# A change to a kernel

A Trainium2 kernel in raw Bass. Each change is traced through the code before it is run; then its result is given, and at the end why.

## The inputs

From the reference program:

~~~python
D_MODEL = 2048
BATCH = 1
SEQ = 512
DEPTH = 2
CHUNK = 64
N_MEM = 256
N_EVEN = (DEPTH + 1) // 2
N_ODD = DEPTH // 2
EPS = 1e-6
A_HEADS = 8
A_HEAD_DIM = 128
A_WIDTH = A_HEADS * A_HEAD_DIM
A_CONV = 4
B_HEADS = 8
B_QK_DIM = 64
B_QK_WIDTH = B_HEADS * 2 * B_QK_DIM
B_V_DIM = 2 * B_QK_DIM
B_WIDTH = B_HEADS * B_V_DIM
Q_BLOCK = 128
ROPE_THETA = 10000.0
C_WIDTH = D_MODEL
C_CONV = 3
M_HEADS = 4
M_HEAD_DIM = 128
M_WIDTH = M_HEADS * M_HEAD_DIM
AB_SIZES = (3 * A_WIDTH, A_WIDTH, A_HEADS, A_HEADS, B_QK_WIDTH, B_QK_WIDTH, B_WIDTH, B_WIDTH)
AB_IN = 4 * A_WIDTH + 2 * A_HEADS + 2 * B_QK_WIDTH + 2 * B_WIDTH
AB_OUT = A_WIDTH + B_WIDTH
kernel_name = 'hybrid_gdn_diffattn_shortconv_trunk'
_drawn_inputs = setup_inputs
def setup_inputs(seed: int = 0) -> dict:
    key = jax.random.key(seed)
    ks = jax.random.split(key, 22)
    f32 = jnp.float32
    def normal(k, shape, scale):
        return jax.random.normal(k, shape, f32) * scale
    def gain(k, shape):
        return 1.0 + normal(k, shape, 0.05)
    dt = jnp.exp(jax.random.uniform(ks[10], (N_EVEN, A_HEADS), f32, math.log(1e-3), math.log(1e-1)))
    return {
        'x': normal(ks[0], (BATCH, SEQ, D_MODEL), 1.0),
        'mem': normal(ks[1], (BATCH, N_MEM, D_MODEL), 1.0),
        'norm_pre': gain(ks[2], (DEPTH, D_MODEL)),
        'norm_post': gain(ks[3], (DEPTH, D_MODEL)),
        'xattn_norm_pre': gain(ks[4], (DEPTH, D_MODEL)),
        'xattn_norm_post': gain(ks[5], (DEPTH, D_MODEL)),
        'mem_norm': gain(ks[6], (DEPTH, D_MODEL)),
        'ab_w_in': normal(ks[7], (N_EVEN, D_MODEL, AB_IN), D_MODEL ** -0.5),
        'a_conv': normal(ks[8], (N_EVEN, A_CONV, 3 * A_WIDTH), A_CONV ** -0.5),
        'a_A_log': jnp.log(jax.random.uniform(ks[9], (N_EVEN, A_HEADS), f32, 1.0, 16.0)),
        'a_dt_bias': jnp.log(jnp.expm1(dt)),
        'a_out_norm': gain(ks[11], (N_EVEN, A_HEAD_DIM)),
        'b_lambda': normal(ks[12], (N_EVEN, 4, B_QK_DIM), 0.1),
        'b_out_norm': gain(ks[13], (N_EVEN, B_V_DIM)),
        'ab_w_out': normal(ks[14], (N_EVEN, AB_OUT, D_MODEL), AB_OUT ** -0.5),
        'c_w_in': normal(ks[15], (N_ODD, D_MODEL, 4 * C_WIDTH), D_MODEL ** -0.5),
        'c_conv': normal(ks[16], (N_ODD, C_CONV, C_WIDTH), C_CONV ** -0.5),
        'c_w_out': normal(ks[17], (N_ODD, C_WIDTH, D_MODEL), C_WIDTH ** -0.5),
        'm_w_q': normal(ks[18], (DEPTH, D_MODEL, 2 * M_WIDTH), D_MODEL ** -0.5),
        'm_w_kv': normal(ks[19], (DEPTH, D_MODEL, 2 * M_WIDTH), D_MODEL ** -0.5),
        'm_w_o': normal(ks[20], (DEPTH, M_WIDTH, D_MODEL), M_WIDTH ** -0.5),
    }
def setup_inputs(seed=0):
    import zlib
    import numpy as np
    out = dict(_drawn_inputs(seed))
    spreads = {}
    factors = {}
    for name, (base, spread) in spreads.items():
        noise = np.random.default_rng([zlib.crc32(name.encode()), seed]).standard_normal(out[name].shape)
        drawn = base * np.exp(spread * noise) if base else spread * noise
        out[name] = jnp.asarray(drawn.astype(out[name].dtype))
    for name, factor in factors.items():
        out[name] = (out[name] * factor).astype(out[name].dtype)
    return out
~~~

## The kernel

This version passes the check below. Parts that the changes do not touch are left out, as marked.

~~~python
import concourse.bass as bass
import concourse.mybir as mybir
import math
from contextlib import ExitStack
import numpy as np
F32, F32R = mybir.dt.float32, mybir.dt.float32r
ALU, ACT, AX = mybir.AluOpType, mybir.ActivationFunctionType, mybir.AxisListType
P = 128
T, D, MEM = 512, 2048, 256
KT = D // P
TT = T // P
EPS = 1e-6
HEADS, HD = 8, 128
QK = 64
MH = 4
CH = 64
LAM_INIT = 0.8 - 0.6 * math.exp(0.0)
AB_B = 4 * 1024 + 2 * HEADS
RAW_SLOTS, SPLIT_SLOTS = 4, 4
CW = 4 * 256
NEG = -1e30
BASE = 16
LEVELS = (16, 32)
AB_ITERS = 8
C_AB, P_AB = 0, 0
C_KV, P_KV = C_AB + 16 * AB_ITERS, P_AB + 4 * AB_ITERS
C_OUT0, P_OUT0 = C_KV + 32, P_KV + 8
C_Q0, P_Q0 = C_OUT0 + 32, P_OUT0 + 8
C_O0, P_O0 = C_Q0 + 16, P_Q0 + 4
C_C, P_C = C_O0 + 8, P_O0 + 8
C_OUT1, P_OUT1 = C_C + 128, P_C + 32
C_Q1, P_Q1 = C_OUT1 + 32, P_OUT1 + 8
C_O1, P_O1 = C_Q1 + 16, P_Q1 + 4
# ... lines 34 to 42 left out
PARAM = {}
# ... lines 44 to 55 left out
    def did(self, name=None):
        self.n += 1
        if name is not None:
            self.book[name] = self.n
        self.book["/"] = max(self.book.get("/", 0), self.n)
        return self.sem, 1
    def __call__(self, name, i=0):
        return self.sem, i * self.book.get("/", 0) + self.book.get(name, 1)
    def last(self):
        return self.sem, self.i * self.book.get("/", 0) + self.n
# ... lines 66 to 72 left out
def weighted(names, first, last, weights):
    at_, total = [0.0], sum(weights.get(n, weights.get(n[0], 1.0)) for n in names[:-1])
# ... lines 75 to 77 left out
def placed(names, first, places):
    at_ = [first]
    for n in names[:-1]:
        at_.append(at_[-1] + places.get(n, places.get(n[0])))
    assert at_[-1] < 64, at_
    return at_
D_PLACES = {"tr": 5, "dk": 6, "qb": 2, "vb": 2, "e1": 3, "e2": 8, "e5": 2, "p": 1, "y4": 3, "y5": 2, "uw": 2,
            "r": 1, "s0": 2, "s2": 2, "s4": 2, "s6": 2, "s": 1, "s7": 4}
B_REPLY = {"vt": 1.2, "a": 0.8, "a00": 2.0, "a10": 2.0, "b": 1.2, "b03": 1.8, "b13": 1.8, "f": 0.6}
D_SLOTS, B_SLOTS = placed(D_HOPS, 1, D_PLACES), weighted(B_HOPS, 18, 63, B_REPLY)
C_PLACES = {"s0": 5, "t": 0, "s": 2, "o": 2, "t3": 2}
C_SLOTS = placed(C_HOPS, 42, C_PLACES)
LAST_UNITS = ([(f, t) for f in (0, 1) for t in range(TT)] + [(f, t) for f in (2, 3) for t in (0, 1)]
# ... lines 91 to 100 stand in the diff
    return HEADS + 2 * (it - 4) + n if like >= 4 else 2 * it + n
START_SPLITS = {(0, 0): 0, (0, 1): 1, (1, 1): 2, (1, 3): 3, (2, 1): 4, (2, 3): 5, (3, 1): 6, (3, 3): 7}
def start_chunk(c):
    return (c % 2, 4 * (c // 2)) if c < 8 else (c // 4, 4 * (c % 4))
def opening_chunk(c):
# ... lines 106 to 108 left out
def hops_at(names, slots, lo, hi):
    return [n for n, s in zip(names, slots) if lo <= s < hi]
def build(nc, books, dram):
    ctx = ExitStack()
    with ctx:
        sb = lambda name, width, dt=F32: ctx.enter_context(nc.sbuf_tensor(name, [P, width], dt))
        sem = lambda name: ctx.enter_context(nc.semaphore(name))
        steps = lambda name: Steps(sem(name), books.setdefault(name, {}))
        X = sb("residual", KT * T)
        H_hi, H_lo = sb("input_hi", KT * T, F32R), sb("input_lo", KT * T, F32R)
        raw = sb("weights_raw", RAW_SLOTS * CW)
        w_hi, w_lo = sb("weights_hi", SPLIT_SLOTS * CW, F32R), sb("weights_lo", SPLIT_SLOTS * CW, F32R)
# ... lines 121 to 127 left out
        acc = [ctx.enter_context(nc.psum_tensor(f"acc{n}", [P, T], F32)) for n in range(4)]
        m01 = ctx.enter_context(nc.psum_tensor("m01", [P, 2, T], F32))
        m23 = ctx.enter_context(nc.psum_tensor("m23", [P, 2, T], F32))
        M = [m01[:, 0, :], m01[:, 1, :], m23[:, 0, :], m23[:, 1, :]]
        c_ = lambda name: const[:, CONST[name][0]:CONST[name][1]]
        p_ = lambda name: par[:, PARAM[name][0]:PARAM[name][1]]
        pcol = lambda name, k: par[:, bass.ds(PARAM[name][0] + k, 1)]
# ... lines 135 to 141 left out
        stat, powed, minus_half = cols(8), cols(8), cols(8)
# ... lines 143 to 176 left out
        v_feat = wk(2 * MEM)
        mem_sum, mem_part = v_feat[:, 0:MEM], v_feat[:, MEM:2 * MEM]
        kv_at = work_w - 4 * MH * MEM
        assert wk.end <= kv_at
        mk, mv = wk(2 * MH * MEM, kv_at), wk(2 * MH * MEM)
# ... lines 182 to 188 stand in the diff
        token_y = lambda f, t: Y[:, t * D + f * T:t * D + (f + 1) * T]
        token_x = lambda f, t: X.rearrange("p (k n) -> p k n", n=T)[:, 4 * f:4 * f + 4, t * P:(t + 1) * P]
        square_sums = beta[:, 0:4 * TT]
        uu, cu, cv, bb = cq[:, 0:2 * T], cq[:, 2 * T:4 * T], cz[:, 0:2 * T], cz[:, 2 * T:4 * T]
        bank = lambda pair, n, width=T: acc[2 * (pair % 2) + n][:, 0:width]
        head2 = lambda t: t.rearrange("p (h n) -> p h n", h=2)
# ... lines 195 to 203 left out
        xt = lambda k: X[:, bass.ds(k * T, T)]
        yt = lambda k: Y[:, bass.ds(k * T, T)]
# ... lines 206 to 213 left out
        hi_ready, lo_ready, chunk_used = sem("hi_ready"), sem("lo_ready"), sem("chunk_used")
        acc_free = sem("acc_free")
        blocks_out, blocks_in, inverse_out, inverse_in = (sem(n) for n in ("blocks_out", "blocks_in", "inverse_out", "inverse_in"))
        const_set = sem("const_set")
        SM, SA, SV, SG = steps("start_mm"), steps("start_act"), steps("start_vec"), steps("start_pool")
        EA, EV = steps("evac_act"), steps("evac_vec")
        GM, GA, GV, GG = steps("delta_mm"), steps("delta_act"), steps("delta_vec"), steps("delta_pool")
        BM, BA, BV, BG = steps("attn_mm"), steps("attn_act"), steps("attn_vec"), steps("attn_pool")
        MM, MA, MV, MG = steps("mem_mm"), steps("mem_act"), steps("mem_vec"), steps("mem_pool")
        OA, OG = steps("outproj_act"), steps("outproj_pool")
        ZA, ZV = steps("split_act"), steps("split_vec")
        NM, NA, NV, NG = steps("norm_mm"), steps("norm_act"), steps("norm_vec"), steps("norm_pool")
# ... lines 226 to 232 left out
        def _(sp):
# ... lines 234 to 312 left out
            def cross_loads(l):
                for c in range(16):
                    j, kt0 = opening_chunk(c)
# ... lines 316 to 339 left out
        def _(act):
            is_split = set()
            def split(g, n=0):
                if isinstance(n, int):
                    g, n = g + 16 * n, 0
                    if g >= CHUNKS or g in is_split:
                        return
                    is_split.add(g)
                c, s = g % RAW_SLOTS, g % SPLIT_SLOTS
                act.wait_ge(raw_in[c], 16 * (g // RAW_SLOTS + 1) + 16 * (16 // RAW_SLOTS) * n)
                if g >= SPLIT_SLOTS:
                    act.wait_ge(chunk_used, 16 * n + g - SPLIT_SLOTS + 1)
                act.activation(w_hi[:, s * CW:(s + 1) * CW], raw[:, c * CW:(c + 1) * CW], ACT.Copy)\
                    .then_inc(hi_ready, 1)
# ... lines 354 to 440 left out
            def attn(name, i):
# ... lines 442 to 455 left out
                elif name[0] == "a":
# ... lines 457 to 461 left out
                    if t < TT:
                        n = (t + 1) * P
                        act.wait_ge(*BV(f"nm{h}{t}", i))
                        for m in range(2):
                            act.activation(prob[:, m * T:m * T + n], M[m][:, 0:n], ACT.Exp, bias=nmx[:, m:m + 1],
                                           scale=QK ** -0.5, accum_out=ssum[:, m:m + 1])\
# ... lines 468 to 482 left out
            def tanh_conv(it, sec, n):
# ... lines 484 to 486 left out
                act.activation(tanh_t[:, n * T:(n + 1) * T], (qc, kc, vc)[sec][:, n * T:(n + 1) * T], ACT.Tanh,
                               scale=0.5).then_inc(*EA.did(f"t{sec}{n}"))
# ... lines 489 to 567 left out
            def take_values(q):
                l, j, pair = q // 4, q % 4, P_KV + q
                act.wait_ge(chunk_used, done_at(pair))
                act.wait_ge(acc_free, 2 * pair)
                act.wait_ge(*MG("pow"))
                for m in range(2):
                    v0 = (l * 2 + m) * MH * HD + 256 * (j - 2)
                    act.activation(mv[:, v0:v0 + 256], bank(pair, m, 256), ACT.Copy, scale=t2[:, m:m + 1])\
                        .then_inc(acc_free, 1)
            for c in range(32):
# ... lines 578 to 583 left out
                    attn("begin_k" if c else "begin", 3)
                for name in hops_at(B_HOPS, B_SLOTS, 2 * c, 2 * c + 2):
                    attn(name, 3)
                if c >= 24:
                    split_input(0, xt, C_OUT0, c - 24, c - 23)
# ... lines 589 to 621 stand in the diff
                    for h in (2 * n, 2 * n + 1):
                        act.wait_ge(acc_free, 2 * (P_Q[l] + 2 + n) + h % 2 + 1)
                        act.activation(zt(h), cz[:, h * T:(h + 1) * T], ACT.Tanh, scale=0.5).then_inc(*CA.did(f"zt{h}"))
                def outputs(n):
                    act.wait_ge(chunk_used, LAYERS_Q[l] + 13)
                    for h in (2 * n, 2 * n + 1):
                        act.wait_ge(*CV(f"y{h}", l))
                        act.activation(H_hi[:, h * T:(h + 1) * T], cq[:, h * T:(h + 1) * T], ACT.Copy)\
                            .then_inc(*CA.did(f"hi{h}"))
# ... lines 631 to 678 left out
            split_input(1, yt, C_OUT1, 12)
            out_phase(2, C_OUT1, P_OUT1, 4)
            norm(2)
            cross(1)
            def last_projection():
                for u, (f, t) in enumerate(LAST_UNITS):
                    if u in (0, 4, 8):
                        for c in (u // 2 + 2, u // 2 + 3):
                            split(C_O1 + c)
                    act.wait_ge(*FM(f"u{u}"))
# ... lines 689 to 695 stand in the diff
                        act.activation(xt(k), M[k % 4], ACT.Copy).then_inc(*FA.did(f"x{k}"))
            last_projection()
        @block.tensor
        def _(pe):
            def rows(out, col, n):
                for t in range(n):
                    last = pe.matmul(out(t), col(t).broadcast_to([P, P]), ident, start=True, stop=True)
                return last
            def chunk(g, pair, kt0, last_kt, width=T, hi=None, lo=None, ready=None, between=None, n=0):
                if isinstance(n, int):
                    g, pair, n = g + 16 * n, pair + 4 * n, 0
                s = g % SPLIT_SLOTS
                hi = hi or (lambda k: H_hi[:, k * T:(k + 1) * T])
                lo = lo or (lambda k: H_lo[:, k * T:(k + 1) * T])
                pe.wait_ge(lo_ready, 16 * n + g + 1)
                if kt0 == 0 and pair >= 2:
                    pe.wait_ge(acc_free, 2 * (pair - 1) + 8 * n)
                for k in range(4):
                    kt = kt0 + k
                    if ready is not None:
                        pe.wait_ge(*ready(kt))
                    for j in range(2):
                        o = s * CW + k * 256 + j * P
                        out = acc[2 * (pair % 2) + j][:, 0:width]
                        pe.matmul(out, w_hi[:, o:o + P], hi(kt), start=kt == 0, stop=False)
                        pe.matmul(out, w_hi[:, o:o + P], lo(kt), start=False, stop=False)
                        last = pe.matmul(out, w_lo[:, o:o + P], hi(kt), start=False, stop=kt == last_kt)
                    if k == 3:
                        last.then_inc(chunk_used, 1)
                    if between is not None:
                        between(k)
# ... lines 727 to 756 left out
            def delta(name, i):
# ... lines 758 to 807 left out
                elif name[0] == "r":
# ... lines 809 to 814 left out
                    for h in range(2):
                        at_ = (h * TT * 2 + c) * P
# ... lines 817 to 877 left out
            def ab_round(it, like):
                hop, i = (delta, it - 1) if like <= 4 else (attn, it - 5)
                names, slots = (D_HOPS, D_SLOTS) if like <= 4 else (B_HOPS, B_SLOTS)
                for c in range(16):
# ... lines 882 to 891 left out
                    j, kt0 = start_chunk(c) if like == 0 else (c // 4, 4 * (c % 4))
                    chunk(C_AB + 16 * like + c, P_AB + 4 * like + j, kt0, KT - 1, between=between,
                          ready=(lambda kt: SV(f"lo{kt}")) if like == 0 and c < 8 and c % 2 == 0 else None, n=it - like)
# ... lines 895 to 899 left out
            def value_chunk(g, pair, kt0, l, between):
# ... lines 901 to 904 left out
                for k in range(4):
                    kt = kt0 + k
# ... lines 907 to 916 left out
            def mem_rms(c, k):
                if (c, k) == (2, 2):
# ... lines 919 to 922 left out
                    last.then_inc(*MM.did("ss"))
                elif (c, k) == (3, 2):
                    pe.wait_ge(*MG("pow"))
                    rows(lambda m: acc[3][:, m * P:(m + 1) * P], lambda m: t2[:, m:m + 1], 2).then_inc(*MM.did("rows"))
            for c in range(32):
# ... lines 928 to 934 left out
                    pe.wait_ge(*MV("rms"))
                if c % 16 >= 8:
                    value_chunk(C_KV + c, P_KV + c // 4, 4 * (c % 4), l, between)
                    continue
# ... lines 939 to 969 stand in the diff
                        s = (g + n) % SPLIT_SLOTS
                        if half == 0:
                            pe.wait_ge(lo_ready, g + n + 1)
                            pe.wait_ge(acc_free, 2 * (pair + n - 1))
                        for kt in (2 * half, 2 * half + 1):
                            pe.wait_ge(*ready(kt))
                            x = slice(kt * T, (kt + 1) * T)
                            for j in range(2):
                                o = s * CW + kt * 256 + j * P
                                pe.matmul(bank(pair + n, j), w_hi[:, o:o + P], H_hi[:, x], start=kt == 0, stop=False)
                                pe.matmul(bank(pair + n, j), w_hi[:, o:o + P], H_lo[:, x], start=False, stop=False)
                                last = pe.matmul(bank(pair + n, j), w_lo[:, o:o + P], H_hi[:, x], start=False, stop=kt == 3)
                        if half == 1:
                            last.then_inc(chunk_used, 1)
            def out_phase(r, c0, p0, per, ready):
# ... lines 985 to 1007 stand in the diff
                        x = slice(kt * T, (kt + 1) * T)
                        at_ = lambda n, j: ((c0 + 2 * q + n) % SPLIT_SLOTS) * CW + k * 256 + j * P
                        pe.wait_ge(*high(kt))
                        if kt == KT - 1:
# ... lines 1012 to 1032 stand in the diff
                if (c, k) == (9, 2):
                    pe.wait_ge(*NV("sum", r))
                    for t in range(TT):
                        last = pe.matmul(M[0][:, t:t + 1], acc_sq[:, t * P:(t + 1) * P], ones, start=True, stop=True)
                    last.then_inc(*NM.did("ss2"))
                if (c, k) == (10, 0):
                    pe.wait_ge(*NG("pow2", r))
                    rows(lambda t: M[1][:, t * P:(t + 1) * P], lambda t: powed[:, t:t + 1], TT)\
                        .then_inc(*NM.did("rows2"))
            def cross(l, r):
                CM.round(l)
                def hop(name):
                    h = int(name[1])
                    if name[0] == "s":
                        pe.wait_ge(acc_free, 2 * (P_Q[l] + h // 2) + h % 2 + 1)
                        if h == 0:
                            pe.wait_ge(*NV("rs", r))
# ... lines 1050 to 1067 left out
                for c in range(8, 16):
# ... lines 1069 to 1072 left out
                    j, kt0 = opening_chunk(c)
# ... lines 1074 to 1076 left out
            def last_projection():
                def part(u, first, end):
                    f, t = LAST_UNITS[u]
                    s = (C_O1 + 2 * f) % SPLIT_SLOTS
                    at_ = slice(t * P, (t + 1) * P)
# ... lines 1082 to 1089 left out
                    for kt in range(first, end):
                        if u < 3:
                            pe.wait_ge(*CV(f"lo{kt}", 1))
                        hi, lo = (H[:, kt * T:(kt + 1) * T][:, at_] for H in (H_hi, H_lo))
# ... lines 1094 to 1098 left out
                def turned(k):
# ... lines 1100 to 1103 left out
                    for t in range(TT):
                        last = pe.transpose(M[k % 4][:, t * P:(t + 1) * P], xt(k)[:, t * P:(t + 1) * P], ident)
                        if t == 0 and k in (6, 14):
                            last.then_inc(chunk_used, 2)
                    last.then_inc(*FM.did(f"x{k}"))
                for u in range(3):
                    part(u, 0, 2)
                for u in range(len(LAST_UNITS)):
                    part(u, 2 if u < 3 else 0, 4)
# ... lines 1113 to 1121 stand in the diff
                for c in range(8 if first else 0, 16):
                    chunk(C_C + c, P_C + c // 4, 4 * (c % 4), KT - 1, n=n,
                          between=(lambda k: next_rms(1, c, k)) if first else None)
            conv_group(0, first=True)
# ... lines 1126 to 1132 stand in the diff
        def _(dve):
            TTO, STT, TS = dve.tensor_tensor, dve.scalar_tensor_tensor, dve.tensor_scalar
            is_split = set()
            def split(g, n=0):
                if isinstance(n, int):
                    g, n = g + 16 * n, 0
                    if g >= CHUNKS or g in is_split:
                        return
                    is_split.add(g)
                c, s = g % RAW_SLOTS, g % SPLIT_SLOTS
                dve.wait_ge(hi_ready, 16 * n + g + 1)
                TTO(w_lo[:, s * CW:(s + 1) * CW], raw[:, c * CW:(c + 1) * CW],
                    w_hi[:, s * CW:(s + 1) * CW].bitcast(F32), ALU.subtract).then_inc(lo_ready, 1)
            dve.wait_ge(params_in, 16)
            def start_low(k):
                dve.wait_ge(*SA(f"hi{k}"))
# ... lines 1149 to 1210 left out
            def delta(name, i):
# ... lines 1212 to 1215 left out
                def halve(s):
# ... lines 1217 to 1221 left out
                    for x in range(n):
                        below = low_n[:, x, 0:16 * s].rearrange("p (j i) -> p i j", i=BASE)[:, s:2 * s, :]
                        first = low_t[:, x, 0:16 * s].rearrange("p (j c) -> p c j", c=BASE)[:, 0:s, :]
# ... lines 1225 to 1382 left out
            def keep(it, sec, n):
                pair = P_AB + 4 * it + 1 + sec
# ... lines 1385 to 1480 left out
            def take_keys(q):
                l, j, pair = q // 4, q % 4, P_KV + q
# ... lines 1483 to 1486 left out
            def split_input(r, src, c0, first=0, end=KT):
# ... lines 1488 to 1491 left out
                for k in range(first, end):
                    dve.wait_ge(*ZA(f"hi{k}", r))
                    TTO(H_lo[:, k * T:(k + 1) * T], src(k), H_hi[:, k * T:(k + 1) * T].bitcast(F32), ALU.subtract)\
                        .then_inc(*ZV.did(f"lo{k}"))
            for c in range(32):
# ... lines 1497 to 1505 left out
                if c in (4, 8, 20, 24):
                    take_keys(c // 4 - 1)
                for name in hops_at(B_HOPS, B_SLOTS, 2 * c, 2 * c + 2):
                    attn(name, 3)
                if c >= 24:
# ... lines 1511 to 1565 stand in the diff
                    if w < 8:
                        dve.wait_ge(*NV.last())
                    TTO(Y[:, 0:w * T] if w > 1 else acc_sq, Y[:, 0:w * T], Y[:, w * T:2 * w * T], ALU.add)\
                        .then_inc(*NV.did("sum"))
                if c == 9:
                    dve.wait_ge(*NM("ss2", r))
                    TS(stat[:, 0:4], M[0][:, 0:4], 1.0 / D, EPS, ALU.mult, ALU.add).then_inc(*NV.did("stat2"))
            def next_rows(r):
                dve.wait_ge(*NM("rows2", r))
                dve.tensor_copy(rs[:, :], M[1]).then_inc(*NV.did("rs"))
                dve.wait_ge(*NV.last())
            def cross(l, r):
# ... lines 1578 to 1581 left out
                def take(n):
                    dve.wait_ge(chunk_used, LAYERS_Q[l] + opening_done(n))
                    for j in range(2):
                        dst = (cq, cz)[n // 2][:, (2 * (n % 2) + j) * T:(2 * (n % 2) + j + 1) * T]
                        if n < 2:
                            dve.tensor_copy(dst, bank(P_Q[l] + n, j)).then_inc(acc_free, 1)
                        else:
                            TTO(dst, bank(P_Q[l] + n, j), rs[:, :], ALU.mult).then_inc(acc_free, 1)
# ... lines 1590 to 1643 left out
            def last_projection():
# ... lines 1645 to 1652 left out
                def added(t):
                    dve.wait_ge(*FG(f"pow{t}"))
                    dve.wait_ge(*FV(f"g3{t}"))
                    for f in range(4):
                        y4 = token_y(f, t).rearrange("p (k n) -> p k n", n=P)
                        STT(out=y4, in0=y4, scalar=powed[:, t:t + 1], in1=token_x(f, t), op0=ALU.mult, op1=ALU.add)\
                            .then_inc(*FV.did(f"z{f}{t}"))
# ... lines 1660 to 1755 left out
        def _(pool):
            def power(src, dst, n):
                return pool.tensor_tensor(dst[:, 0:n], src[:, 0:n], minus_half[:, 0:n], ALU.pow)
# ... lines 1759 to 1772 left out
                pool.tensor_tensor(powed[:, 0:8], k_den, half, ALU.pow).then_inc(*GG.did("pow"))
# ... lines 1774 to 1783 left out
            def attention_pair(i):
# ... lines 1785 to 1790 left out
                for src, dst, tag in ((qc, qr, "q"), (kc, kr, "k")):
                    pool.tensor_tensor(head2(dst), head2(src), cos, ALU.mult).then_inc(*BG.did("cos_" + tag))
                if i == 3:
                    pool.wait_ge(*MV("stat"))
                    pool.tensor_tensor(t2[:, 0:2], t1[:, 0:2], minus_half[:, 0:2], ALU.pow).then_inc(*MG.did("pow"))
                for h in range(2):
                    pool.wait_ge(*BV(f"stat{h}", i))
                    power(stat, powed, 4).then_inc(*BG.did(f"pow{h}"))
# ... lines 1799 to 1801 left out
            for r in range(3):
                OG.round(r)
                NG.round(r)
                if r == 0:
                    pool.wait_ge(reloaded, 16 * KT)
                elif r == 2:
                    pool.wait_ge(*VV("y1", 7))
# ... lines 1809 to 1826 stand in the diff
                pool.wait_ge(*FV(f"stat{t}"))
                pool.tensor_tensor(powed[:, t:t + 1], stat[:, t:t + 1], minus_half[:, 0:1], ALU.pow).then_inc(*FG.did(f"pow{t}"))
def done_at(pair):
    for p0, c0, n, per in ((P_O1, C_O1, 8, 1), (P_Q1, C_Q1, 4, 4), (P_OUT1, C_OUT1, 8, 4), (P_C, C_C, 32, 4),
                           (P_O0, C_O0, 8, 1), (P_AB, C_AB, 52, 4)):
        if not isinstance(pair, int) or pair >= p0:
            return c0 + per * (pair - p0 + 1)
# ... lines 1834 to 1869 left out
    for final in (False, True):
# ... lines 1871 to 1878 left out
~~~

## The check

Each version is built for the chip and then run in the instruction-level simulator with its race detector on. The run must end, and the outputs must be finite and agree with the reference within bounds. A version can fail by a data race, a semaphore race, a deadlock, NaN or inf, wrong values, a read of memory that it has not written, or a refusal by the build. The simulator fills memory that was never written with NaN and refuses most reads of bytes that still belong to an earlier tile.

## Change 1, to the kernel above

~~~diff
--- before.py
+++ after.py
@@ -91,10 +91,11 @@
               + [(f, t) for t in (2, 3) for f in (2, 3)])
 PROJECTED_AFTER = 0
 AHEAD = 2
-ACT_AHEAD, VECTOR_AHEAD = (1, 6, 7, 11, 12), (5, 8, 9, 13, 14)
+ACT_AHEAD, VECTOR_AHEAD = (8, 9, 11, 13), (9, 10, 12, 14)
+HALF, EARLY = T // 2, 8
 def split_ahead(split, tiles_, k, c0):
     if k in tiles_:
-        split(c0 + tiles_.index(k) + 3)
+        split(c0 + tiles_.index(k) + 4)
 def ab_done(pair):
     return C_AB + 4 * (pair - P_AB + 1)
 def z_head(it, like, n):
@@ -182,7 +183,11 @@
         mem_in_sb = work[:, kv_at:kv_at + KT * MEM]
         Y, acc_sq, cq, cz = wk(KT * T, 0), wk(T), wk(MH * T), wk(MH * T)
         assert wk.end <= kv_at
-        sqt, rs_sq = cq[:, 0:2 * T], acc_sq
+        rs_sq = acc_sq
+        sqt = lambda k: cq[:, (k % 2 if k < 12 else k - 12) * T:((k % 2 if k < 12 else k - 12) + 1) * T]
+        token_half = lambda part: slice(part * HALF, (part + 1) * HALF)
+        last_half = lambda t, part: t.rearrange("p (j n) -> p j n", j=2)[:, :, token_half(part)]
+        row_bank = lambda part: M[1 + part]
         cp, cpt = Y[:, 0:2 * T], Y[:, 2 * T:4 * T]
         zt = lambda h: Y[:, (4 + h) * T:(5 + h) * T]
         gain = lambda f: (mk, mv)[f // 2][:, f % 2 * T:(f % 2 + 1) * T]
@@ -589,33 +594,55 @@
             take_values(7)
             def out_square(r, n, pair):
                 for j in range(2):
-                    final = (n, j) == (7, 1)
-                    act.wait_ge(*((chunk_used, done_at(pair)) if final else (acc_free, 2 * pair + j + 1)))
+                    act.wait_ge(acc_free, 2 * pair + j + 1)
                     if n:
                         act.wait_ge(*OG(f"a{2 * n + j - 2}", r))
-                    act.activation(sqt[:, j * T:(j + 1) * T], bank(pair, j) if final else yt(2 * n + j), ACT.Square)\
-                        .then_inc(*OA.did(f"s{2 * n + j}"))
+                    act.activation(sqt(2 * n + j), yt(2 * n + j), ACT.Square).then_inc(*OA.did(f"s{2 * n + j}"))
+            def last_square(r, part, pair):
+                act.wait_ge(*((chunk_used, done_at(pair)) if part else NM("y0", r)))
+                act.activation(last_half(cq[:, 2 * T:4 * T], part), head2(bank(pair, part)), ACT.Square)\
+                    .then_inc(*OA.did(f"s14{part}"))
             def out_phase(r, c0, p0, per):
                 OA.round(r)
                 for n in range(8):
                     for c in range(per):
-                        split(c0 + per * n + c + 1)
+                        if c0 + per * n + c + 1 < c0 + 8 * per:
+                            split(c0 + per * n + c + 1)
                         if c == 0 and n:
                             out_square(r, n - 1, p0 + n - 1)
-                for c in (1, 2):
-                    split(c0 + 8 * per + c)
-                out_square(r, 7, p0 + 7)
+                if per == 1:
+                    for c in range(3):
+                        split(c0 + 8 + c)
+                last_square(r, 0, p0 + 7)
+                if per == 1:
+                    last_square(r, 1, p0 + 7)
+                    split(c0 + 8 + 3)
+                else:
+                    for c in range(2):
+                        split(c0 + 8 * per + c)
             def norm(r):
                 NA.round(r)
                 gain = ("x_pre", "norm_pre", "x_pre")[r]
-                layer = (0, 1, 1)[r]
+                layer, c0, last = (0, 1, 1)[r], (C_Q0, C_C, C_Q1)[r], (P_OUT0 + 7, P_O0 + 7, P_OUT1 + 7)[r]
+                def high(k, tag, part):
+                    act.wait_ge(*NG(f"x{k}{tag}", r))
+                    act.activation(H_hi[:, k * T:(k + 1) * T][:, part], xt(k)[:, part], ACT.Copy,
+                                   scale=pcol(gain, layer * KT + k)).then_inc(*NA.did(f"hi{k}{tag}"))
+                for k in range(2, EARLY):
+                    high(k, "a", token_half(0))
+                    if k == 3:
+                        split(c0 + 2)
+                    if k == 4 and r != 1:
+                        last_square(r, 1, last)
+                    if k == 6:
+                        split(c0 + 3)
                 for k in range(KT):
-                    act.wait_ge(*(NG(f"x{k}", r) if k > 1 else NV(f"x{k}", r)))
                     if k > 1:
-                        act.activation(H_hi[:, k * T:(k + 1) * T], xt(k), ACT.Copy, scale=pcol(gain, layer * KT + k))\
-                            .then_inc(*NA.did(f"hi{k}"))
+                        high(k, "b" if k < EARLY else "", token_half(1) if k < EARLY else slice(0, T))
+                    else:
+                        act.wait_ge(*NV(f"x{k}b", r))
                     act.activation(yt(k), xt(k), ACT.Square).then_inc(*NA.did(f"sq{k}"))
-                    split_ahead(split, ACT_AHEAD, k, (C_Q0, C_C, C_Q1)[r])
+                    split_ahead(split, ACT_AHEAD, k, c0)
             def cross(l):
                 CA.round(l)
                 def gate(n):
@@ -689,7 +716,7 @@
                     if u > 1:
                         pf, pt = LAST_UNITS[u - 2]
                         act.wait_ge(*FA(f"s{pf}{pt}"))
-                    act.activation(sqt[:, (u % 2) * T:(u % 2 + 1) * T], acc[u % 4][:, :], ACT.Square,
+                    act.activation(sqt(u % 2), acc[u % 4][:, :], ACT.Square,
                                    accum_out=square_sums[:, 4 * t + f:4 * t + f + 1]).then_inc(*FA.did(f"s{f}{t}"))
                     for k in (2 * u, 2 * u + 1) if u < 8 else ():
                         act.wait_ge(*FM(f"x{k}"))
@@ -939,31 +966,53 @@
                 chunk(C_KV + c, P_KV + c // 4, 4 * (c % 4), KT - 1, width=MEM, between=between,
                       ready=(lambda kt: MV(f"lo{l}{kt}")) if c % 16 < 4 else None,
                       hi=lambda k: mem_h(H_hi, l, k), lo=lambda k: mem_h(H_lo, l, k))
-            def ss_part(part, first, final):
-                for t in range(TT):
+            def ss_part(part, first, tiles_=range(TT)):
+                for t in tiles_:
                     last = pe.matmul(M[0][:, t:t + 1], part[:, t * P:(t + 1) * P], ones, start=first and t == 0,
-                                     stop=final, skip_group_check=True)
+                                     stop=True, skip_group_check=True)
                 return last
-            def last_chunk(g, pair, kt0, last_kt, r):
-                s = g % SPLIT_SLOTS
-                pe.wait_ge(lo_ready, g + 1)
-                if kt0 == 0:
-                    pe.wait_ge(acc_free, 2 * (pair - 1))
-                for j in range(2):
-                    for k in range(4):
-                        kt = kt0 + k
-                        o = s * CW + k * 256 + j * P
-                        x = slice(kt * T, (kt + 1) * T)
-                        pe.matmul(bank(pair, j), w_hi[:, o:o + P], H_hi[:, x], start=kt == 0, stop=False)
-                        pe.matmul(bank(pair, j), w_hi[:, o:o + P], H_lo[:, x], start=False, stop=False)
-                        last = pe.matmul(bank(pair, j), w_lo[:, o:o + P], H_hi[:, x], start=False, stop=kt == last_kt)
-                    if j == 0:
-                        last.then_inc(*NM.did("last0"))
-                    else:
-                        last.then_inc(chunk_used, 1)
-                    if j == int(last_kt < KT - 1):
-                        pe.wait_ge(*OG("a13", r))
-                        ss_part(acc_sq, True, False)
+            def last_sums(r, part):
+                pe.wait_ge(*OA(f"s14{part}", r))
+                for k in (14, 15):
+                    last = ss_part(sqt(k), False, (2 * part, 2 * part + 1))
+                last.then_inc(*NM.did(f"ss{part}"))
+            def norm_rows(r, part):
+                pe.wait_ge(*NG(f"pow{part}", r))
+                rows(lambda t: row_bank(part)[:, t * P:(t + 1) * P], lambda t: powed[:, t:t + 1], 2 + 2 * part)\
+                    .then_inc(*NM.did(f"rows{part}"))
+            def whole_sums(r):
+                pe.wait_ge(*OG("a11", r))
+                ss_part(acc_sq, True)
+                for k in (12, 13):
+                    pe.wait_ge(*OA(f"s{k}", r))
+                    ss_part(sqt(k), False)
+            def last_pair(g, pair, per, r):
+                pe.wait_ge(acc_free, 2 * (pair - 1))
+                for part in range(2):
+                    for c in range(per):
+                        s = (g + c) % SPLIT_SLOTS
+                        if part == 0:
+                            pe.wait_ge(lo_ready, g + c + 1)
+                        for j in range(2):
+                            out = bank(pair, part)[:, token_half(j)]
+                            for k in range(4):
+                                kt, o = 4 * c + k, s * CW + k * 256 + j * P
+                                hi, lo = (H[:, kt * T:(kt + 1) * T][:, token_half(part)] for H in (H_hi, H_lo))
+                                pe.matmul(out, w_hi[:, o:o + P], hi, start=j == 0 and kt == 0, stop=False,
+                                          skip_group_check=True)
+                                pe.matmul(out, w_hi[:, o:o + P], lo, start=False, stop=False, skip_group_check=True)
+                                last = pe.matmul(out, w_lo[:, o:o + P], hi, start=False, stop=kt == 4 * per - 1,
+                                                 skip_group_check=True)
+                            if part and j:
+                                last.then_inc(chunk_used, 1)
+                            elif j and c == per - 1:
+                                last.then_inc(*NM.did("y0"))
+                            if part == 0 and c == per - 1 and j == int(per == 1):
+                                whole_sums(r)
+                            if part and (c, j) == (0, 0):
+                                last_sums(r, 0)
+                            if part and (c, j) == ((1, 0) if per > 1 else (0, 1)):
+                                norm_rows(r, 0)
             def two_chunks(g, pair, ready):
                 for half in range(2):
                     for n in range(2):
@@ -985,23 +1034,40 @@
                 NM.round(r)
                 if per == 1:
                     two_chunks(c0, p0, ready)
-                for n in range(0 if per > 1 else 2, 8):
+                for n in range(0 if per > 1 else 2, 7):
                     for c in range(per):
-                        if n == 7 and c == per - 1:
-                            last_chunk(c0 + per * n + c, p0 + n, 4 * c, 4 * per - 1, r)
-                        else:
-                            chunk(c0 + per * n + c, p0 + n, 4 * c, 4 * per - 1, ready=ready if n == 0 else None)
-            def norm(r):
-                pe.wait_ge(*OA("s14", r))
-                ss_part(sqt[:, 0:T], False, False)
-                pe.wait_ge(*OA("s15", r))
-                ss_part(sqt[:, T:2 * T], False, True).then_inc(*NM.did("ss"))
-                pe.wait_ge(*NG("pow", r))
-                rows(lambda t: M[1][:, t * P:(t + 1) * P], lambda t: powed[:, t:t + 1], TT).then_inc(*NM.did("rows"))
+                        chunk(c0 + per * n + c, p0 + n, 4 * c, 4 * per - 1, ready=ready if n == 0 else None)
+                last_pair(c0 + 7 * per, p0 + 7, per, r)
             def opening(r, c0, p0):
-                high = lambda kt: NA(f"hi{kt}", r) if kt > 1 else NV(f"hi{kt}", r)
-                pe.wait_ge(acc_free, 2 * p0)
-                for q in range(4):
+                for part, tag in enumerate("ab"):
+                    for q, n in ((0, 0), (0, 1), (1, 0), (1, 1)):
+                        if part == 0:
+                            pe.wait_ge(lo_ready, c0 + 2 * q + n + 1)
+                            if q == 0:
+                                pe.wait_ge(acc_free, 2 * (p0 - 1 + n))
+                        for k in range(4):
+                            kt = 4 * q + k
+                            hi, lo = (H[:, kt * T:(kt + 1) * T][:, token_half(part)] for H in (H_hi, H_lo))
+                            at_ = [((c0 + 2 * q + n) % SPLIT_SLOTS) * CW + k * 256 + j * P for j in range(2)]
+                            out = [bank(p0 + n, j)[:, token_half(part)] for j in range(2)]
+                            if n == 0:
+                                pe.wait_ge(*(NA(f"hi{kt}{tag}", r) if kt > 1 else NV(f"hi{kt}{tag}", r)))
+                            for j in range(2):
+                                pe.matmul(out[j], w_hi[:, at_[j]:at_[j] + P], hi, start=part == 0 and kt == 0, stop=False,
+                                          skip_group_check=True)
+                                pe.matmul(out[j], w_lo[:, at_[j]:at_[j] + P], hi, start=False, stop=False,
+                                          skip_group_check=True)
+                            if n == 0:
+                                pe.wait_ge(*NV(f"lo{kt}{tag}", r))
+                            for j in range(2):
+                                last = pe.matmul(out[j], w_hi[:, at_[j]:at_[j] + P], lo, start=False, stop=False,
+                                                 skip_group_check=True)
+                        if part:
+                            last.then_inc(chunk_used, 1)
+                        elif q == 0:
+                            (last_sums, norm_rows)[n](r, 1)
+                high = lambda kt: NA(f"hi{kt}", r)
+                for q in (2, 3):
                     pe.wait_ge(lo_ready, c0 + 2 * q + 2)
                     for k in range(4):
                         kt = 4 * q + k
@@ -1012,21 +1078,26 @@
                             pe.wait_ge(*NV(f"lo{kt}", r))
                             for n, j in ((0, 0), (0, 1), (1, 0), (1, 1)):
                                 o = at_(n, j)
-                                pe.matmul(bank(p0 + n, j), w_hi[:, o:o + P], H_hi[:, x], start=False, stop=False)
-                                pe.matmul(bank(p0 + n, j), w_lo[:, o:o + P], H_hi[:, x], start=False, stop=False)
-                                last = pe.matmul(bank(p0 + n, j), w_hi[:, o:o + P], H_lo[:, x], start=False, stop=True)
+                                pe.matmul(bank(p0 + n, j), w_hi[:, o:o + P], H_hi[:, x], start=False, stop=False,
+                                          skip_group_check=True)
+                                pe.matmul(bank(p0 + n, j), w_lo[:, o:o + P], H_hi[:, x], start=False, stop=False,
+                                          skip_group_check=True)
+                                last = pe.matmul(bank(p0 + n, j), w_hi[:, o:o + P], H_lo[:, x], start=False, stop=True,
+                                                 skip_group_check=True)
                                 if j == 1:
                                     last.then_inc(chunk_used, 1)
                             continue
                         for n, j in ((0, 0), (0, 1), (1, 0), (1, 1)):
                             o = at_(n, j)
-                            pe.matmul(bank(p0 + n, j), w_hi[:, o:o + P], H_hi[:, x], start=kt == 0, stop=False)
-                            pe.matmul(bank(p0 + n, j), w_lo[:, o:o + P], H_hi[:, x], start=False, stop=False)
+                            pe.matmul(bank(p0 + n, j), w_hi[:, o:o + P], H_hi[:, x], start=False, stop=False,
+                                      skip_group_check=True)
+                            pe.matmul(bank(p0 + n, j), w_lo[:, o:o + P], H_hi[:, x], start=False, stop=False,
+                                      skip_group_check=True)
                         pe.wait_ge(*NV(f"lo{kt}", r))
                         for n, j in ((0, 0), (0, 1), (1, 0), (1, 1)):
                             o = at_(n, j)
-                            last = pe.matmul(bank(p0 + n, j), w_hi[:, o:o + P], H_lo[:, x], start=False,
-                                             stop=kt == KT - 1)
+                            last = pe.matmul(bank(p0 + n, j), w_hi[:, o:o + P], H_lo[:, x], start=False, stop=False,
+                                             skip_group_check=True)
                             if k == 3 and j == 1:
                                 last.then_inc(chunk_used, 1)
             def next_rms(r, c, k):
@@ -1113,9 +1184,7 @@
                     for k in (2 * u, 2 * u + 1) if u < 8 else ():
                         turned(k)
             out_phase(0, C_OUT0, P_OUT0, 4, lambda kt: ZV(f"lo{kt}", 0))
-            norm(0)
             cross(0, 0)
-            norm(1)
             def conv_group(n, first=False):
                 if first:
                     opening(1, C_C, P_C)
@@ -1126,7 +1195,6 @@
             with pe.Fori(1, 8) as n:
                 conv_group(n)
             out_phase(2, C_OUT1, P_OUT1, 4, lambda kt: ZV(f"lo{kt}", 1))
-            norm(2)
             cross(1, 2)
             last_projection()
         @block.vector
@@ -1511,55 +1579,81 @@
                     split_input(0, xt, C_OUT0, c - 24, c - 23)
             def out_phase(r, c0, p0, per):
                 def take(n):
-                    if n < 7:
-                        dve.wait_ge(chunk_used, done_at(p0 + n))
+                    dve.wait_ge(chunk_used, done_at(p0 + n))
                     for j in range(2):
-                        if n == 7:
-                            dve.wait_ge(*(OA("s15", r) if j else NM("last0", r)))
                         dve.tensor_copy(yt(2 * n + j), bank(p0 + n, j)).then_inc(acc_free, 1)
                 for n in range(8):
                     for c in range(per):
-                        split(c0 + per * n + c + 1)
+                        if c0 + per * n + c + 1 < c0 + 8 * per:
+                            split(c0 + per * n + c + 1)
                         if c == 0 and n:
                             take(n - 1)
-                for c in (1, 2):
-                    split(c0 + 8 * per + c)
-                take(7)
+                if per == 1:
+                    for c in range(3):
+                        split(c0 + 8 + c)
+            def take_last(r, part):
+                pair = (P_OUT0 + 7, P_O0 + 7, P_OUT1 + 7)[r]
+                dve.wait_ge(*OA(f"s14{part}", r))
+                dve.tensor_copy(last_half(Y[:, 14 * T:16 * T], part), head2(bank(pair, part)))\
+                    .then_inc(*((acc_free, 2) if part else NV.did()))
             def norm(r):
                 NV.round(r)
-                dve.wait_ge(*NM("ss", r))
-                TS(stat[:, 0:4], M[0][:, 0:4], 1.0 / D, EPS, ALU.mult, ALU.add).then_inc(*NV.did("stat"))
-                dve.wait_ge(*NM("rows", r))
                 post = ("norm_post", "x_post", "norm_post", "x_post")[r]
                 pre = ("x_pre", "norm_pre", "x_pre", None)[r]
                 layer, next_layer = r // 2, (0, 1, 1, 1)[r]
-                def scaled(k):
-                    STT(out=yt(k), in0=yt(k), scalar=pcol(post, layer * KT + k), in1=M[1], op0=ALU.mult, op1=ALU.mult)\
-                        .then_inc(*NV.did(f"y{k}"))
-                def whole(k):
-                    dve.wait_ge(*NV(f"y{k}", r))
-                    TTO(xt(k), xt(k), yt(k), ALU.add).then_inc(*NV.did(f"x{k}"))
+                c0 = (C_Q0, C_C, C_Q1)[r]
+                def stat_of(part):
+                    dve.wait_ge(*NM(f"ss{part}", r))
+                    o = slice(2 * part, 2 * part + 2)
+                    TS(stat[:, o], M[0][:, o], 1.0 / D, EPS, ALU.mult, ALU.add).then_inc(*NV.did(f"stat{part}"))
+                def scaled(k, tag, part):
+                    STT(out=yt(k)[:, part], in0=yt(k)[:, part], scalar=pcol(post, layer * KT + k), in1=row_bank(int(tag != "a"))[:, part],
+                        op0=ALU.mult, op1=ALU.mult).then_inc(*NV.did(f"y{k}{tag}"))
+                def whole(k, tag, part):
+                    dve.wait_ge(*NV(f"y{k}{tag}", r))
+                    TTO(xt(k)[:, part], xt(k)[:, part], yt(k)[:, part], ALU.add).then_inc(*NV.did(f"x{k}{tag}"))
                     dve.wait_ge(*NV.last())
-                    TS(H_hi[:, k * T:(k + 1) * T], xt(k), pcol(pre, next_layer * KT + k), None, ALU.mult)\
-                        .then_inc(*NV.did(f"hi{k}"))
-                    low(k)
-                def low(k):
-                    dve.wait_ge(*(NA(f"hi{k}", r) if k > 1 else NV.last()))
-                    STT(out=H_lo[:, k * T:(k + 1) * T], in0=xt(k), scalar=pcol(pre, next_layer * KT + k),
-                        in1=H_hi[:, k * T:(k + 1) * T].bitcast(F32), op0=ALU.mult, op1=ALU.subtract)\
-                        .then_inc(*NV.did(f"lo{k}"))
-                dve.wait_ge(acc_free, 2 * (P_OUT0 + 8, P_O0 + 8, P_OUT1 + 8, P_O1 + 8)[r])
-                scaled(0)
-                whole(0)
-                scaled(1)
-                scaled(2)
-                whole(1)
-                for k in range(3, KT + 2):
-                    if k < KT:
-                        scaled(k)
-                    if k == 3 or k > 4:
-                        low(k - 1 if k == 3 else k - 2)
-                    split_ahead(split, VECTOR_AHEAD, k, (C_Q0, C_C, C_Q1)[r])
+                    TS(H_hi[:, k * T:(k + 1) * T][:, part], xt(k)[:, part], pcol(pre, next_layer * KT + k), None, ALU.mult)\
+                        .then_inc(*NV.did(f"hi{k}{tag}"))
+                    low(k, tag, part)
+                def low(k, tag, part):
+                    dve.wait_ge(*(NA(f"hi{k}{tag}", r) if k > 1 else NV.last()))
+                    STT(out=H_lo[:, k * T:(k + 1) * T][:, part], in0=xt(k)[:, part], scalar=pcol(pre, next_layer * KT + k),
+                        in1=H_hi[:, k * T:(k + 1) * T][:, part].bitcast(F32), op0=ALU.mult, op1=ALU.subtract)\
+                        .then_inc(*NV.did(f"lo{k}{tag}"))
+                take_last(r, 0)
+                stat_of(0)
+                if r == 1:
+                    take_last(r, 1)
+                    split(c0 + 3)
+                else:
+                    split(c0)
+                for part, end in enumerate((EARLY, KT)):
+                    tile_ = lambda k: (k, "ab"[part] if k < EARLY else "", token_half(part) if k < EARLY else slice(0, T))
+                    if part:
+                        split(c0 + 3)
+                        stat_of(1)
+                    dve.wait_ge(*NM(f"rows{part}", r))
+                    scaled(*tile_(0))
+                    whole(*tile_(0))
+                    scaled(*tile_(1))
+                    scaled(*tile_(2))
+                    whole(*tile_(1))
+                    if part == 0:
+                        split(c0 + 1)
+                    for k in range(3, end + 2):
+                        if k == EARLY and part:
+                            dve.wait_ge(acc_free, 2 * (P_OUT0 + 8, P_O0 + 8, P_OUT1 + 8)[r])
+                        if k < end:
+                            scaled(*tile_(k))
+                        if k == 3 or k > 4:
+                            low(*tile_(k - 1 if k == 3 else k - 2))
+                        if part:
+                            split_ahead(split, VECTOR_AHEAD, k, c0)
+                        elif k == 5 and r != 1:
+                            take_last(r, 1)
+                        elif k == 6:
+                            split(c0 + 2)
                 dve.wait_ge(*NA("sq15", r))
             def sum_squares(r, c):
                 for w in {7: (8,), 8: (4, 2, 1)}.get(c, ()):
@@ -1809,18 +1903,22 @@
                 else:
                     pool.wait_ge(*NM("ss2", r - 1))
                 pool.memset(acc_sq, 0.0).then_inc(*OG.did())
-                for k in range(KT - 2):
+                for k in range(KT - 4):
                     pool.wait_ge(*OA(f"s{k}", r))
                     pool.wait_ge(*OG.last())
-                    pool.tensor_tensor(acc_sq, acc_sq, sqt[:, (k % 2) * T:(k % 2 + 1) * T], ALU.add)\
-                        .then_inc(*OG.did(f"a{k}"))
-                pool.wait_ge(*NV("stat", r))
-                power(stat, powed, 4).then_inc(*NG.did("pow"))
-                for k in range(KT):
-                    if k < 2:
-                        continue
-                    pool.wait_ge(*NV(f"y{k}", r))
-                    pool.tensor_tensor(xt(k), xt(k), yt(k), ALU.add).then_inc(*NG.did(f"x{k}"))
+                    pool.tensor_tensor(acc_sq, acc_sq, sqt(k), ALU.add).then_inc(*OG.did(f"a{k}"))
+                def added(k, tag, part):
+                    pool.wait_ge(*NV(f"y{k}{tag}", r))
+                    pool.tensor_tensor(xt(k)[:, part], xt(k)[:, part], yt(k)[:, part], ALU.add)\
+                        .then_inc(*NG.did(f"x{k}{tag}"))
+                for part, tag in enumerate("ab"):
+                    o = slice(2 * part, 2 * part + 2)
+                    pool.wait_ge(*NV(f"stat{part}", r))
+                    pool.tensor_tensor(powed[:, o], stat[:, o], minus_half[:, o], ALU.pow).then_inc(*NG.did(f"pow{part}"))
+                    for k in range(2, EARLY):
+                        added(k, tag, token_half(part))
+                for k in range(EARLY, KT):
+                    added(k, "", slice(0, T))
                 pool.wait_ge(*NV("stat2", r))
                 power(stat, powed, 4).then_inc(*NG.did("pow2"))
             for t in range(TT):
~~~

### Trace

1. Hunks in order.
   - Constants: new AHEAD tuples, `HALF=256`, `EARLY=8`, and `split_ahead` now starts at +4.
   - Views: `sqt(k)` over all four T-wide slots of `cq`, `last_half`, and `row_bank` = M[1] or M[2].
   - ACT: `last_square`, reordered splits, `norm` in token halves a/b for tiles 2..7, and `sqt(u % 2)` in the last projection.
   - PE: `last_pair`, `last_sums`, `norm_rows`, `whole_sums`, `opening` in halves, and the separate `norm` calls removed.
   - DVE: `take_last` (the second call adds 2 to `acc_free`) and `norm` in halves.
   - Pool: 12 adds into `acc_sq`, `pow0`/`pow1`, and x tiles in halves.

2. Does the accumulation in `last_pair` survive its bank layout? `bank(pair, part)` holds 256 tokens for j=0 in columns 0..255 and for j=1 in 256..511. Only `start=j == 0 and kt == 0` clears, and it covers the whole 2 KiB bank. The first j=1 matmul finds clear bits and overwrites; c=1..3 adds. The `start` never recurs in that bank. `head2(bank)` gives [P,2,256] as j × tokens, and `last_half` puts that at the matching places of tiles 14 and 15. The shapes agree.

3. `opening`: part 0, kt=0 starts each of the four banks and writes columns 0..255. Part 1 begins on columns 256..511 with `start=False` over clear bits, so it overwrites. q=2,3 add at full width to bits set by both halves. No later start remains.

4. `sqt` slots: k=10 goes to slot 0, k=11 to slot 1, k=12 to slot 0, k=13 to slot 1. s12 waits on a10 and s13 on a11, so Pool has read them. s140/s141 write slots 2,3, which Pool never reads. PE reads 12,13 in `whole_sums` after OA s12, s13, and 14,15 after `OA(f"s14{part}")`. `cq` is 4T wide, and the assert places it below `kv_at`. The next writer printed, `take(0)` in cross, waits for `chunk_used` values raised after `last_sums(r, 1)` on PE, whose matmuls complete in program order.

5. M[0]: could `last_sums(r,1)` write while DVE reads it in `stat_of(0)`? The Trainium skill's PSUM page makes same-bank overlap an error even for disjoint columns. PE has already waited on `NG(pow0)` in `norm_rows(r,0)`, and pow0 waits on stat0. For per=1 this sits at (0,1), still before `opening`. Closed. Rows: part 0 fills M[1] tokens 0..255, and part 1 fills all of M[2] from powed 0..3. Tag "a" reads M[1]; "b" and "" read M[2]. PE's part-1 rows write M[2], a different bank from the M[1] that DVE reads for tag "a". Pool writes powed 2:4 in pow1, and PE's part-0 rows read 0:2, so the columns are disjoint.

6. acc banks: DVE `take_last` waits for ACT's square of the same bank, so the two readers do not meet. PE meanwhile writes the other bank of the pair. `opening` n=0 waits for `2*(p0-1)`, meaning pair p0-2 is free. n=1 waits for `2*p0`, which needs the +2 from `take_last(r,1)`. The part-0 copy is also behind the NV values that n=0 waited for.

7. H buffers: part a overwrites columns 0..255 while PE may still read H in `last_pair` part 1. PE reads only `token_half(1)` there. Part a depends on rows0, issued after every part-0 matmul. Part b depends on ss1, issued in `opening`, after all of `last_pair`. Disjoint, then ordered.

8. The removed DVE wait on `acc_free` before `scaled(0)`: who orders DVE's copy into yt(0) and ACT's read of it? DVE waits for s140, and ACT reached s140 after waiting for `acc_free` through pair 6 and after s0..s13. Tiles 14,15 are scaled after the wait at k=8. The read-after-write is covered.

9. Names and counts per round. OA: s0..s13, s140, s141, 16 in each round. NM: y0, ss0, rows0, ss1, rows1, ss2, rows2 in the same order for both values of per. In NV, `take_last(r,0)` adds one each round, while the part-1 copy uses `acc_free`, so its different place in r=1 does not shift numbers. NG and NA follow one order; OG is memset plus a0..a11. Printed waits use names that exist. Unprinted waits on an old name such as `x3` would default silently to 1; those lines are left out.

10. Split order, r=0: ACT runs c0, c0+1 at phase end, +2 at k=3, +3 at k=6, and +4..+7 at k=8,9,11,13. DVE runs c0, +1 after `whole(1)`, +2 at k=6, +3 at part 1, and +4..+7 at k=9,10,12,14. Both are in g order. For r=1, +0..+3 come early and the later calls are no-ops through `is_split`. The end stays at +7, as before.

11. Deadlock, per=4. ACT's split(c0) needs the last pair's first chunk, counted at part 1 c=0 after `last_sums(r,0)`, which needs s140, already issued. PE stops at (1,0) for pow0, which needs stat0, issued by DVE before its `split(c0)`. No cycle. DVE at k=5 waits for s141; ACT issues it after high(4,"a"), which needs y4a, scaled at k=4, and all of `last_pair`. PE then runs q=0 n=0, `last_sums(1)`, and n=1 with `acc_free` met. `norm_rows(r,1)` needs pow1, from Pool after x7a and stat1. DVE reaches stat_of(1) after `split(c0+3)`, whose hi needs `chunk_used` ≥ c0. PE at (1,1) waits for `lo_ready` c0+4, met by that split.

12. Deadlock, part 1. DVE k=9 waits for hi of +4. ACT at k=8 needs x8 (y8 scaled) and `chunk_used` ≥ c0+1, which PE gives after lo0b..lo3b, done by k=5. k=12 needs c0+3, so lo4b..lo7b, and low(7) ran at k=9. k=14 needs c0+4, the same tiles. Satisfied.

13. Deadlock, per=1. Split +10 needs `chunk_used` c0+7, before the last pair. s141 needs the final increment, which precedes PE's pow0 wait. Split +11 follows it. DVE's `take_last(1,1)` therefore ends.

14. ACT's full-width `yt(k)` square waits for x{k}b, after both halves of `yt(k)` were read. Half loops: part 0 lows 2..7 at k=3,5,6,7,8,9; part 1 lows 2..15. None is missed. Engines and memories of the new operands are legal: Pool touches only SBUF, and each matmul stays in one bank.

15. Forecast: a pass. The riskiest new access is the part-a overwrite of H_hi/H_lo during `last_pair` part 1, closed by `H[:, kt * T:(kt + 1) * T][:, token_half(part)]` and the rows0 chain. The remaining doubt lies in lines left out that may use old names.

Verdict before the run: it passes the check (chance of passing: 85 in 100).

### Result

The version passed the check. It also gave the right result on a Trainium2 chip.

## Why change 1 passed

A near version failed with a data race:

~~~text
PsumBankConflict: PSUM bank conflict (core 0): Activation READ(acc2) and the earlier DVE READ(acc2) both use PSUM bank 2, partitions 0-31, and nothing orders them: the earlier instruction is DVE instruction #1045 and engine Activation is only synchronized with DVE instructions through #1044.
Prior Instruction I-14405 : DVE TensorCopy wait:S[norm_mm]>=1 out=[dt.float32@work_set+7168:[[17024, 128], [1, 256]]] in=[dt.float32@acc2_set:[[512, 128], [1, 256]]]  update:S[norm_vec]++1
[cut]
~~~

From that version to this one (the hunks that bear on the fault; 3 others are left out):

~~~diff
--- before.py
+++ after.py
@@ -187,4 +187,6 @@
         sqt = lambda k: cq[:, (k % 2 if k < 12 else k - 12) * T:((k % 2 if k < 12 else k - 12) + 1) * T]
         token_half = lambda part: slice(part * HALF, (part + 1) * HALF)
+        last_half = lambda t, part: t.rearrange("p (j n) -> p j n", j=2)[:, :, token_half(part)]
+        row_bank = lambda part: M[1 + part]
         cp, cpt = Y[:, 0:2 * T], Y[:, 2 * T:4 * T]
         zt = lambda h: Y[:, (4 + h) * T:(5 + h) * T]
@@ -598,11 +600,7 @@
                     act.activation(sqt(2 * n + j), yt(2 * n + j), ACT.Square).then_inc(*OA.did(f"s{2 * n + j}"))
             def last_square(r, part, pair):
-                for j in range(2):
-                    if part and j:
-                        act.wait_ge(chunk_used, done_at(pair))
-                    else:
-                        act.wait_ge(*NM(f"y{14 + j}{part}", r))
-                    act.activation(sqt(14 + j)[:, token_half(part)], bank(pair, j)[:, token_half(part)], ACT.Square)\
-                        .then_inc(*OA.did(f"s{14 + j}{part}"))
+                act.wait_ge(*((chunk_used, done_at(pair)) if part else NM("y0", r)))
+                act.activation(last_half(cq[:, 2 * T:4 * T], part), head2(bank(pair, part)), ACT.Square)\
+                    .then_inc(*OA.did(f"s14{part}"))
             def out_phase(r, c0, p0, per):
                 OA.round(r)
@@ -997,9 +995,9 @@
                             pe.wait_ge(lo_ready, g + c + 1)
                         for j in range(2):
-                            out = bank(pair, j)[:, token_half(part)]
+                            out = bank(pair, part)[:, token_half(j)]
                             for k in range(4):
                                 kt, o = 4 * c + k, s * CW + k * 256 + j * P
                                 hi, lo = (H[:, kt * T:(kt + 1) * T][:, token_half(part)] for H in (H_hi, H_lo))
-                                pe.matmul(out, w_hi[:, o:o + P], hi, start=part == 0 and kt == 0, stop=False,
+                                pe.matmul(out, w_hi[:, o:o + P], hi, start=j == 0 and kt == 0, stop=False,
                                           skip_group_check=True)
                                 pe.matmul(out, w_hi[:, o:o + P], lo, start=False, stop=False, skip_group_check=True)
@@ -1008,6 +1006,6 @@
                             if part and j:
                                 last.then_inc(chunk_used, 1)
-                            elif c == per - 1:
-                                last.then_inc(*NM.did(f"y{14 + j}{part}"))
+                            elif j and c == per - 1:
+                                last.then_inc(*NM.did("y0"))
                             if part == 0 and c == per - 1 and j == int(per == 1):
                                 whole_sums(r)
@@ -1596,8 +1594,7 @@
             def take_last(r, part):
                 pair = (P_OUT0 + 7, P_O0 + 7, P_OUT1 + 7)[r]
-                for j in range(2):
-                    dve.wait_ge(*(OA(f"s15{part}", r) if j else NM(f"y14{part}", r)))
-                    dve.tensor_copy(yt(14 + j)[:, token_half(part)], bank(pair, j)[:, token_half(part)])\
-                        .then_inc(*((acc_free, 1) if part else NV.did()))
+                dve.wait_ge(*OA(f"s14{part}", r))
+                dve.tensor_copy(last_half(Y[:, 14 * T:16 * T], part), head2(bank(pair, part)))\
+                    .then_inc(*((acc_free, 2) if part else NV.did()))
             def norm(r):
                 NV.round(r)
~~~

The easiest place to break was the last pair's evacuation, where ACT squares and DVE copies the same PSUM results while the tensor engine still works on the pair.

In the near version each bank held one `j` and both token halves. `take_last` took its first copy on `NM(f"y14{part}", r)`, and `last_square` waited on the same name before reading the same `bank(pair, 0)`. Nothing ordered the two readers. The message fits: the DVE copy waits `S[norm_mm]>=1`, the first NM step, and reads 256 columns of `acc2`. P_OUT0 + 7 is pair 47, which is odd, so its bank 0 is `acc2`. The Activation partner is likely the part-0 square, because the message does not print that instruction. The PSUM page of the Trainium skill makes two reads by different engines of one bank and quadrant a collision, even at disjoint columns.

Here `out = bank(pair, part)[:, token_half(j)]` gives each token half its own bank, and one square covers both `j`. `dve.wait_ge(*OA(f"s14{part}", r))` puts the copy behind that square. The tensor engine fills `acc3` while `acc2` is read, and the part-1 square reads `acc3`. The start flag `j == 0 and kt == 0` clears each bank once, so the `j=1` columns overwrite and then accumulate.

The trace in hindsight. The forecast was right. Step 6 decided it: the copy waits for the square of the same bank, and the tensor engine writes the other bank. Step 2 supports it for the shared start flag. Step 15 named the H overwrite as the riskiest access; that is closed as stated, but the near version broke at the bank readers of step 6. The doubt in steps 9 and 15 about old names in left-out lines is settled by the passing run, as is the deadlock tracing of steps 11 to 13. The chip run gave the right result too.

To carry over. When a PSUM evacuation is cut into pieces, check for each bank and quadrant that any two engines touching it, two readers included, are ordered by a wait of one on the other, direct or through a third engine, since a shared wait on the producer does not order them.
